# A change to a kernel

A Trainium2 kernel in raw Bass. Each change is traced through the code before it is run; then its result is given, and at the end why.

## The inputs

From the reference program:

~~~python
D_MODEL = 1024
BATCH = 1
SEQ = 512
DEPTH = 2
N_A = DEPTH // 2
N_B = DEPTH - N_A
H_A = 4
DK_A = D_MODEL // H_A
DV_A = 2 * DK_A
WIDTH_A = H_A * DV_A
CHUNK = 128
ROPE_BASE_A = 10000.0
H_B = 16
QK_NOPE = 128
QK_ROPE = 64
V_HEAD = 128
Q_LORA = 768
KV_LORA = 512
WIDTH_B = H_B * V_HEAD
Q_BLOCK = 128
ROPE_BASE_B = 10000.0
IN_A = H_A * DK_A * 2 + WIDTH_A + WIDTH_A
IN_B = Q_LORA + WIDTH_B
DEEPNORM_ALPHA = (2.0 * DEPTH) ** 0.25
DEEPNORM_BETA = (8.0 * DEPTH) ** -0.25
DEPTH_2 = 1
MIX_WIDTH = D_MODEL
POOL_WIDTH = MIX_WIDTH // 2
POOL_WINDOWS = (2, 4, 8, 16)
N_POOL_GROUPS = len(POOL_WINDOWS)
POOL_GROUP = POOL_WIDTH // N_POOL_GROUPS
NA_WIDTH = MIX_WIDTH - POOL_WIDTH
NA_HEAD_DIM = 64
NA_HEADS = NA_WIDTH // NA_HEAD_DIM
GRID_W = 64
WIN_ROWS = 8
WIN_COLS = 16
COL_BLOCK = 16
COL_BAND = 2 * WIN_COLS
N_COL_BLOCKS = GRID_W // COL_BLOCK
D_FF = 4 * D_MODEL
IN_WIDTH = POOL_WIDTH + 3 * NA_WIDTH
EPS = 1e-6
_drawn_inputs = setup_inputs
def setup_inputs(seed=0):
    out = dict(first_inputs(seed))
    for name, value in second_inputs(seed + 1).items():
        if name != "x":
            out[name + "_2"] = value
    return out
def setup_inputs(seed=0):
    import zlib
    import numpy as np
    out = dict(_drawn_inputs(seed))
    spreads = {}
    factors = {'b_q_norm': 8.0,
     'kv_norm': 8.0,
     'norm_mix_g_2': 4.723,
     'norm_mlp_g_2': 3.364,
     'final_g_2': 2.868}
    for name, (base, spread) in spreads.items():
        noise = np.random.default_rng([zlib.crc32(name.encode()), seed]).standard_normal(out[name].shape)
        drawn = base * np.exp(spread * noise) if base else spread * noise
        out[name] = __import__('jax').numpy.asarray(drawn.astype(out[name].dtype))
    for name, factor in factors.items():
        out[name] = (out[name] * factor).astype(out[name].dtype)
    return out
~~~

## The kernel

This version passes the check below. Parts that the changes do not touch are left out, as marked.

~~~python
from collections import namedtuple
from contextlib import ExitStack
import numpy as np
import concourse.bass as bass
from concourse import mybir
F32 = mybir.dt.float32
F32R = mybir.dt.float32r
BF16 = mybir.dt.bfloat16
ALU = mybir.AluOpType
ACT = mybir.ActivationFunctionType
AX = mybir.AxisListType.X
P = 128
SEQ = 512
# ... lines 14 to 20 left out
HA, DKA, DVA = 4, 256, 512
# ... lines 22 to 59 left out
PK = 4
# ... lines 61 to 70 left out
HALF = SEQ // 2
COL_CG, COL_QG, COL_PS = 0, KC, KC + KQ
COLS = COL_PS + 4
KT_AT = [0, 512, 896, 1152]
Q_ORDER = (3, 0, 2, 1)
TURNS = [(0, 3), (0, 0), (0, 2), (0, 1), (1, 3), (1, 2), (1, 1), (2, 3), (2, 2), (3, 3)]
TRI = 1280
LAST = ((0, 0), (1, 0), (0, 1), (2, 0), (2, 1), (3, 0), (3, 1))
SPLITS = 9
AQ, A_B11, AK, A_B21, A_B22, A_T1, A_T2, A_T3, A_T4 = range(9)
A_B12 = 9
A_PANEL = {AQ: 0, AK: 1, A_B11: 2, A_B21: 3, A_B12: 4, A_B22: 5}
BY_POOL = {AQ: 0, A_B11: 1, AK: 2, A_B21: 3, A_B22: 4}
BY_DVE = {A_T1: 0, A_T2: 1, A_T3: 2, A_T4: 3}
S_ORDER = (3, 2, 1, 0)
SUMS_AT = {(1, A_B11): (0,), (1, A_B22): (1, 2, 3), (2, A_B11): (4,), (2, A_B22): (5, 6), (3, A_B11): (7,)}
# ... lines 87 to 95 left out
        self.eng, self.sem, self.n, self.i, self.per = eng, sem, 0, 0, 0
# ... lines 97 to 106 left out
def program(nc, t, out):
    with ExitStack() as ctx:
# ... lines 109 to 113 left out
        def sem(name):
            return ctx.enter_context(nc.semaphore(name))
# ... lines 116 to 139 left out
        with ExitStack() as h:
            vs_b = sb("vs_b", [P, 2, 2, PK, HALF], F32R, h)
# ... lines 142 to 151 left out
        with ExitStack() as h:
# ... lines 153 to 159 left out
            gate = sb("gate", [P, TT, DVA], F32, h)
            s_hi = sb("s_hi", [P, TRI], F32R, h)
            s_lo = sb("s_lo", [P, TRI], F32R, h)
            decay = sb("decay", [P, SEQ], F32, h)
            rope_a = sb("rope_a", [P, 2, SEQ], F32, h)
            work = sb("work", [P, 4, SEQ], F32, h)
# ... lines 166 to 298 left out
        a_shi = sem("a_shi")
        a_slo = sem("a_slo")
# ... lines 301 to 306 left out
        a_m = sem("a_m")
# ... lines 308 to 313 left out
        b_cms = sem("b_cms")
        b_csd = sem("b_csd")
        b_crs = sem("b_crs")
        b_ctok = sem("b_ctok")
        b_ct = sem("b_ct")
        b_chi = sem("b_chi")
        b_clo = sem("b_clo")
        b_ql = sem("b_ql")
        b_qss = sem("b_qss")
        b_qms = sem("b_qms")
        b_qsd = sem("b_qsd")
        b_qrs = sem("b_qrs")
        b_qtok = sem("b_qtok")
        b_qtl = sem("b_qtl")
        b_qt = sem("b_qt")
        b_qhi = sem("b_qhi")
        b_qlo = sem("b_qlo")
        b_ktok = sem("b_ktok")
        b_kr = sem("b_kr")
        b_kr32 = sem("b_kr32")
        b_krhi = sem("b_krhi")
        b_krlo = sem("b_krlo")
        a_ld = (*landed, aux["ropeb"], aux["kr"])
# ... lines 337 to 342 stand in the diff
        m_qlo = sem("m_qlo")
        m_kv = sem("m_kv")
        m_kvhi = sem("m_kvhi")
        m_kvlo = sem("m_kvlo")
        m_s = sem("m_s")
        m_nb = sem("m_nb")
        m_exp = sem("m_exp")
        m_p = sem("m_p")
        m_t = sem("m_t")
        m_pthi = sem("m_pthi")
        m_ptlo = sem("m_ptlo")
        m_g = sem("m_g")
        m_th = sem("m_th")
        m_gt = sem("m_gt")
        m_o = sem("m_o")
        m_og = sem("m_og")
        l_mk = sem("l_mk")
        l_dup = sem("l_dup")
        l_w = sem("l_w")
        l_wl = sem("l_wl")
        l_v = sem("l_v")
        l_vt = sem("l_vt")
        l_u = sem("l_u")
# ... lines 366 to 477 left out
        ADD, SUB = ALU.add, ALU.subtract
# ... lines 479 to 486 left out
        A_STAGE = {AQ: 0, A_B22: 0, AK: 1, A_B12: 1, A_T3: 1, A_B11: 2, A_T1: 2, A_T2: 2, A_T4: 2, A_B21: 3}
        kept1 = grow[:, :].rearrange("p (a n) -> p a n", a=2)
        xt_k = xres[:, :, :].rearrange("p t (a n) -> p (t a) n", a=2)
        def a_staged(h, j):
            if j == A_B21:
                return (oT[:, 8:12, :] if h == 0 else gate[:, :, :]).rearrange("p a n -> p (a n)")
# ... lines 493 to 496 left out
        def a_operand(j):
            h, t = slice(0, HALF), slice(HALF, SEQ)
            return {A_B11: (xhi[:, 0:4, h], xlo[:, 0:4, h]), A_T1: (vs_a[:, 0, 0], vs_a[:, 0, 1]),
                    A_T2: (vs_a[:, 1, 0], vs_a[:, 1, 1]), A_T3: (vs_b[:, 0, 0], vs_b[:, 0, 1]),
                    A_B22: (vs_b[:, 1, 0], vs_b[:, 1, 1]), A_B21: (xhi[:, 4:8, h], xlo[:, 4:8, h]),
# ... lines 502 to 508 left out
        def _(sp):
# ... lines 510 to 516 left out
            for c, r in enumerate(FIRST_W):
# ... lines 518 to 523 left out
            for h in range(HA):
                if h == 0:
                    head_load(h, A_B11)
# ... lines 527 to 529 left out
                    head_load(h, AK)
                    head_load(h, A_B21)
                else:
                    sp.wait_ge(g_plo, 10 * h)
                    sp.wait_ge(g_sum, 3 + 4 * h - 1)
                    head_load(h, AQ)
                    sp.wait_ge(g_dlo, 8 * h - 2)
                    head_load(h, AK)
                    sp.wait_ge(g_dlo, 8 * h)
                    head_load(h, A_B11)
                sp.wait_ge(g_plo, 10 * h + 2)
                head_load(h, A_B22)
                if h:
                    sp.wait_ge(a_on, 4 * h)
                    head_load(h, A_B21)
# ... lines 545 to 554 left out
            sp.wait_ge(g_sum, 3 + 4 * HA - 1)
# ... lines 556 to 558 left out
            sp.wait_ge(a_m, 7 * HA)
# ... lines 560 to 620 left out
            def up_load(n):
# ... lines 622 to 629 left out
                to = up_set(n)[0]
                c, c2 = slice(512 * (i % 4), 512 * (i % 4) + 512), slice(1024 * (i % 2), 1024 * (i % 2) + 1024)
                if n % 2 == 0:
                    sp.dma_start(to[:, 0:512], t["usum"][0, i // 4, :, c]).then_inc(d_ld[(UA + n) % 3], 16)
                    sp.dma_start(to[:, 512:1536], t["w"][UP + 8 + i // 2, :, c2]).then_inc(d_ld[(UA + n) % 3], 16)
                else:
                    sp.dma_start(to[:, 0:512], t["w"][UP + 4 + i // 4, :, c]).then_inc(d_ld[(UA + n) % 3], 16)
                    sp.dma_start(to[:, 512:1024], t["usum"][1, i // 4, :, c]).then_inc(d_ld[(UA + n) % 3], 16)
# ... lines 638 to 650 left out
        def _(pool):
            def split_lo(p, width=PAN, n=0):
                for s in range(2):
# ... lines 654 to 656 left out
                    pool.tensor_tensor(lo[:, r], stage[p % 2][:, r], hi[:, r].bitcast(F32), ALU.subtract
                                       ).then_inc(w_lo, 1)
            def add_to_sum(st, i, g, src, copies, sums):
# ... lines 660 to 662 left out
                pool.dma_start(sum_panel(st, i, g), src, accum_op=ALU.add, max_dma_last_dim=8192).then_inc(t_sum, 16)
# ... lines 664 to 673 left out
            def up_sum(k, g):
                pool.wait_ge(t_copy, 16 * ((12, 20)[k] + 1))
                pool.dma_start(t["usum"][k, g, :, :], t["w"][UP + g, :, 0:PAN], accum_op=ALU.add, max_dma_last_dim=8192
                               ).then_inc(t_sum, 16)
            def weights_lo(st, d):
                hi, lo = seven_parts(st, d)
                for b in range(2):
                    r = slice(b * PAN // 2, (b + 1) * PAN // 2)
                    pool.wait_ge(d_thi, 2 * (st.at + d) + b + 1)
                    pool.tensor_tensor(lo[:, r], seven_stage(st, d)[:, r], hi[:, r].bitcast(F32), ALU.subtract
                                       ).then_inc(d_tlo, 1)
            def operand_lo(st, d):
                hi, lo = operand_parts(st, d)
                pool.wait_ge(d_shi, st.op + d + 1)
                pool.tensor_tensor(lo, operand(st, d), hi.bitcast(F32), ALU.subtract).then_inc(d_slo, 1)
            def head_lo(h, j):
                hi, lo = a_parts(h, j)
                for b in range(2):
                    r = slice(b * PAN // 2, (b + 1) * PAN // 2)
                    pool.wait_ge(g_hi, 2 * (SPLITS * h + j) + b + 1)
                    pool.tensor_tensor(lo[:, r], a_staged(h, j)[:, r], hi[:, r].bitcast(F32), ALU.subtract
                                       ).then_inc(g_plo, 1)
            for c, r in enumerate(FIRST_W):
# ... lines 697 to 705 stand in the diff
                            if i < 4:
                                sum_step(AO, i, (4, 8), 0)
                            else:
                                add_to_sum(AO, 1 if i < 6 else 3, i % 2, sum_panel(AO, 0 if i < 6 else 1, i % 2), 8,
                                           4 if i < 6 else 6)
            pool.wait_ge(g_plo, 10 * HA)
            pool.sem_inc(w_lo, 2 * B0 - 10 * HA)
            weights_lo(AO, 0)
            weights_lo(AO, 1)
            pool.wait_ge(t_sum, 16 * 8)
            pool.wait_ge(w_lo, 2 * (B0 + 1))
            for p in range(B0 + 1, M0 - 1):
                split_lo(p)
                up_sum(0, p - B0 - 1)
            split_lo(M0 - 1, PAN_R)
            up_sum(0, 3)
            for m in range(3 * PAIRS):
                split_lo(M0 + m, PANEL if m % 3 == 0 else PAN)
                if m < 3:
                    up_sum(1, m)
                elif m == 3:
                    up_sum(1, 3)
                if 3 <= m < 11:
# ... lines 729 to 736 left out
            def quarter(p, s):
                (hi, lo), r = parts(p), slice(s * PAN // 4, (s + 1) * PAN // 4)
                pool.wait_ge(w_hi, MORE + 2 * p + s // 2 + 1)
                last = pool.tensor_tensor(lo[:, r], stage[p % 2][:, r], hi[:, r].bitcast(F32), ALU.subtract)
                if s % 2:
                    last.then_inc(w_lo, 1)
            def band_lo(hp):
# ... lines 744 to 747 left out
                pool.tensor_tensor(nv_lo[:, b, :, :], nv[:, b, :, :], nv_hi[:, b, :, :].bitcast(F32), ALU.subtract
# ... lines 749 to 765 left out
            def up_lo(n, halves=(0, 1)):
                for b in halves:
# ... lines 768 to 770 left out
                    pool.tensor_tensor(lo[:, r], x[:, r], hi[:, r].bitcast(F32), ALU.subtract).then_inc(d_tlo, 1)
# ... lines 772 to 775 left out
            pool.tensor_tensor(up_s4, up_s2, up_x[:, 4:8, :], ALU.subtract).then_inc(d_sum, 2)
# ... lines 777 to 781 left out
        def _(pe):
# ... lines 783 to 860 left out
            def seven(st, d, blocks, dst=None, c0=0, c1=512, start=False):
                s_hi, s_lo = operand_parts(st, d)
# ... lines 863 to 865 left out
                for kk in range(PK):
                    if kk % 2 == 0:
                        pe.wait_ge(d_tlo, 2 * (st.at + d) + kk // 2 + 1)
                    for a in blocks:
                        r = slice(a * P, (a + 1) * P)
                        to = bank[st.banks[f][a]][:, c0:c1] if dst is None else dst
                        last = split_dots(pe, to, s_hi[:, kk, r], s_lo[:, kk, r], wh[:, kk, c0:c1], wl[:, kk, c0:c1],
# ... lines 873 to 891 left out
            def turned_product(h, j):
                wh, wl = [w.rearrange("p (k n) -> p k n", k=KX) for w in a_parts(h, j)]
                if h and j == AK:
                    pe.wait_ge(a_ot, 4 * h - 2)
                for m in range(2):
                    c = slice(m * P, (m + 1) * P)
                    for k in range(KX):
                        if m == 0 and k in (0, KX // 2):
                            head_need(h, j, k > 0)
                        last = split_dots(pe, (W if j == AQ else Y)[m][:, :], wh[:, k, c], wl[:, k, c], xhi[:, k, :],
                                          xlo[:, k, :], k == 0, k == KX - 1)
                    last.then_inc(a_qk, 1)
            def block_product(h, j, banks, onto=False):
# ... lines 905 to 913 left out
                last.then_inc(a_m, 1)
            X, W, Y, Z = bank[0:2], bank[2:4], bank[4:6], bank[6:8]
            def head(h):
                if h:
                    pe.wait_ge(a_c, 12 * h)
                block_product(h, A_B11, X)
                turned_product(h, AK)
                pe.wait_ge(a_k1, 2 * h + 2)
                block_product(h, A_B21, X, True)
                pe.wait_ge(a_q32, 4 * h + 3)
                if h == 0:
                    pe.wait_ge(vs_l, 1)
                block_product(h, A_B22, Y)
                pe.wait_ge(a_qklo, 4 * h + 4)
                if h:
                    pe.wait_ge(a_ot, 4 * h)
                for kt in S_ORDER:
                    for d in range(2):
                        r = slice(kt * P, (kt + 1) * P)
                        to = (W + Z)[kt][:, 0:SEQ - kt * P]
                        last = split_dots(pe, to, qk_hi[:, 2 + d, r], qk_lo[:, 2 + d, r],
                                          qk_hi[:, d, kt * P:], qk_lo[:, d, kt * P:], d == 0, d == 1)
                    last.then_inc(a_s, 1)
                pe.wait_ge(a_vlo, 4 * h + 2)
                if h == 0:
                    pe.wait_ge(vs_l, 2)
                block_product(h, A_T1, X)
                pe.wait_ge(a_dec, 4 * h + 2)
                if h == 0:
                    pe.wait_ge(vs_l, 3)
# ... lines 944 to 950 stand in the diff
                def inner(q, kts):
                    for kt in kts:
                        r = slice(KT_AT[kt] + (q - kt) * P, KT_AT[kt] + (q - kt + 1) * P)
                        last = split_dots(pe, B[q][:, :], s_hi[:, r], s_lo[:, r], v_hi[:, kt, :], v_lo[:, kt, :],
                                          kt == 0, kt == q)
                    if kt == q:
                        last.then_inc(a_o, 1)
                pe.wait_ge(a_slo, 4 * h + 4)
                pe.wait_ge(a_c, 12 * h + 6)
                inner(0, (0,))
                inner(1, (0, 1))
                inner(2, (0, 1))
                inner(3, (0, 1))
                pe.wait_ge(a_vlo, 4 * h + 3)
                inner(2, (2,))
                pe.wait_ge(a_vlo, 4 * h + 4)
                inner(3, (2, 3))
            def turn_head(h):
                pe.wait_ge(aux["const"], 48)
                pe.wait_ge(a_sc, 1 + 4 * h + 4)
                for j in range(VT):
                    for q in range(TT):
                        last = pe.transpose(B[j][:, q * P:(q + 1) * P], onorm[:, q, j * P:(j + 1) * P], ident[:, :])
# ... lines 974 to 990 left out
            for h in range(HA):
                head(h)
                if h + 1 < HA:
                    pe.wait_ge(a_gt, 4 * h + 4)
                    turned_product(h + 1, AQ)
# ... lines 996 to 1048 left out
            with pe.Fori(0, PAIRS // 2) as it:
                for s in range(2):
# ... lines 1051 to 1090 left out
                    def turn(e, i):
                        dst = [bank[1], bank[2], bank[3]] if e == 0 else [bank[2], bank[3], bank[4]]
                        kt, q = TURNS[i]
                        if i < 4:
                            pe.wait_ge(m_p, c(8, 4 * e + i + 1))
                        at = (q - kt) * P + (256 if kt == 3 else 0)
                        src = q * (q + 1) // 2 * P + kt * P
                        last = pe.transpose(dst[min(kt, 2)][:, at:at + P], prob[:, src:src + P], ident[:, :])
                        if i in (3, 6, 9):
                            last.then_inc(m_t, 1)
                    def attend(e, dst):
                        for kt in range(TT):
                            if kt < 3:
                                pe.wait_ge(m_ptlo, c(6, 3 * e + kt + 1))
                            r = slice(KT_AT[kt], KT_AT[kt] + SEQ - kt * P)
                            last = split_dots(pe, dst[:, kt * P:], vb_hi[:, kt, e * VH:(e + 1) * VH],
                                              vb_lo[:, kt, e * VH:(e + 1) * VH], pt_hi[:, r], pt_lo[:, r],
                                              kt == 0, kt == TT - 1)
# ... lines 1109 to 1326 left out
            for i in range(UPN):
                if i >= 2:
                    pe.wait_ge(u_r, i - 1)
                for k, f in enumerate(UP_TURN if i else UP_FIRST):
# ... lines 1331 to 1355 left out
        def _(act):
# ... lines 1357 to 1497 left out
            for c, x in enumerate(FIRST_X[0:3]):
                act.dma_start(xt_view[:, x, :], t["xT"][:, x, :]).then_inc(xt_ld[c], 16)
            for c, r in enumerate(FIRST_W):
# ... lines 1501 to 1508 left out
            X, W = bank[0:2], bank[2:4]
            def head_hi(h, j, ready, count):
                act.wait_ge(*ready)
                act.wait_ge(*count)
                for b in range(2):
                    r = slice(b * PAN // 2, (b + 1) * PAN // 2)
                    copy(a_parts(h, j)[0][:, r], a_staged(h, j)[:, r], g_hi)
            def operand_sum_hi(i, sums):
                act.wait_ge(vs_s, sums)
                src = (gate[:, 2:4, :], vs_2[:, :, :], gate[:, 0:2, :], onorm[:, 2:4, :])[i]
                copy((vs_a, vs_a, vs_b, vs_b)[i][:, i % 2, 0], src.rearrange("p t (a n) -> p (t a) n", a=2), vs_h)
            head_hi(0, A_B11, (a_ld[2], 16), (f_hi, 5))
            def head(h):
# ... lines 1522 to 1524 left out
                head_hi(h, AK, (a_ld[1], 32 * h + 16), (a_qk, 4 * h + 2))
                if h:
                    turned_out(h - 1)
                else:
                    head_hi(h, A_B21, (a_ld[3], 16), (a_m, 1))
                for m in range(2):
                    act.wait_ge(a_q32, 4 * h + (m + 1))
                    copy(qk_hi[:, m, :], work[:, m % 2 * 2, :], a_qkhi)
                if h == 0:
                    operand_sum_hi(3, 3)
                else:
                    head_hi(h, A_B21, (a_ld[3], 16 * h + 16), (a_m, 7 * h + 1))
                for a in range(2):
                    act.wait_ge(a_m, 7 * h + 1)
                    copy(kept1[:, a, :], X[a][:, :], a_k1)
                if h == 0:
                    operand_sum_hi(0, 3)
                    operand_sum_hi(1, 3)
                    operand_sum_hi(2, 4)
                head_hi(h, A_B22, (a_ld[0], 32 * h + 32), (a_qk, 4 * h + 4))
                for m in range(2, 4):
                    act.wait_ge(a_q32, 4 * h + (m + 1))
                    copy(qk_hi[:, m, :], work[:, m % 2 * 2, :], a_qkhi)
                for q in range(2):
                    act.wait_ge(a_m, 7 * h + 2)
# ... lines 1550 to 1556 stand in the diff
                    copy(s_hi[:, KT_AT[kt]:KT_AT[kt] + SEQ - kt * P], work[:, kt, 0:SEQ - kt * P], a_shi)
                if h == HA - 1:
# ... lines 1559 to 1565 stand in the diff
                def tanh(q):
                    if q < 2:
                        act.wait_ge(a_c, 12 * h + 9 + q)
                    else:
                        act.wait_ge(a_gt, 4 * h + q - 1)
                    act.activation(W[q % 2][:, :], gate[:, q, :], ACT.Tanh, scale=0.5).then_inc(a_th, 1)
                if h + 1 < HA:
                    head_hi(h + 1, AQ, (a_ld[0], 32 * h + 48), (a_m, 7 * h + 6))
                else:
                    act.wait_ge(a_m, 7 * h + 6)
                    weights_hi(AO, 0)
                    act.dma_start(xres[:, :, :], t["x"]).then_inc(aux["x"], 16)
                for q in range(TT):
                    tanh(q)
                for q in range(2, TT):
                    act.wait_ge(a_c, 12 * h + 9 + q)
                    copy(v_hi[:, q, :], kept1[:, q - 2, :], a_vhi)
                if h + 1 < HA:
                    head_hi(h + 1, A_B11, (a_ld[2], 16 * h + 32), (a_m, 7 * h + 7))
                else:
                    act.wait_ge(a_m, 7 * HA)
                    weights_hi(AO, 1)
                    operand_hi(AO, 2)
# ... lines 1589 to 1596 left out
                    act.wait_ge(a_t, 4 * h + j + 1)
                    copy(oT[:, 4 * h + j, :], B[j][:, :], a_ot)
            for h in range(HA):
                head(h)
            act.wait_ge(a_o, 4 * HA)
            act.dma_start(rows[:, :, :], t["ln"][0]).then_inc(aux["rows"], 16)
            for d in range(3, 14):
                if d == 3:
                    turned_out(HA - 1)
                rounded(AO, d)
            act.activation(eps[:, 2:3], eps[:, 0:1], ACT.Sqrt)
            norms(0, ln=0, scratch=gate[:, :, :].rearrange("p (t a) n -> p t (a n)", a=2), round_=1, next_panel=B0,
                  free=d_pe, free1=d_pe, done=AO.at + 13)
            act.wait_ge(n_x, TT)
            act.dma_start(wkr[:, :], t["wkr"]).then_inc(aux["kr"], 16)
            act.dma_start(mask[:, :], t["mask"]).then_inc(aux["kr"], 16)
            act.dma_start(rope_b[:, :, :], t["rope_b"]).then_inc(aux["ropeb"], 16)
            split_hi(B0 + 2, d_pe, AO.at + 14)
            act.wait_ge(aux["kr"], 16 * HA + 32)
            copy(wkr_hi[:, :], wkr[:, :], b_w)
            for q in range(TT):
                act.wait_ge(b_c, q + 1)
                act.activation(c_tok[:, q, :], E[q][:, :], ACT.Square, accum_out=small[:, 3, q:q + 1]
                               ).then_inc(b_css, 1)
            act.wait_ge(b_cms, 4 + 1)
            act.activation(small[:, 1, 0:TT], small[:, 0, 0:TT], ACT.Sqrt).then_inc(b_csd, 1)
            act.wait_ge(b_crs, 4 + 1)
            for q in range(TT):
                copy(c_tok[:, q, :], E[q][:, :], b_ctok, small[:, 2, q:q + 1])
            split_hi(B0 + 3, b_c, TT)
            for j in range(KC):
                act.wait_ge(b_ct, j + 1)
                copy(c_hi[:, j, :], E[j][:, :], b_chi, cols[:, COL_CG + j:COL_CG + j + 1])
            split_hi(B0 + 4, half_done, 2, PAN_R)
            for q in range(TT):
                act.wait_ge(b_ql, q + 1)
                act.activation(q_tok[:, q, 0:512], O[q][:, :], ACT.Square, accum_out=small[:, 3, 4 + q:5 + q]
                               ).then_inc(b_qss, 1)
            split_hi(M0, b_ql, TT, PANEL)
            for q in range(TT):
                act.wait_ge(b_ql, TT + q + 1)
                act.activation(q_tok[:, q, 512:768], E[q][:, 0:256], ACT.Square, accum_out=small[:, 3, q:q + 1]
                               ).then_inc(b_qss, 1)
                act.wait_ge(b_qms, q + 1)
                act.activation(small[:, 1, 4 + q:5 + q], small[:, 0, 4 + q:5 + q], ACT.Sqrt).then_inc(b_qsd, 1)
                act.wait_ge(b_qrs, q + 1)
                copy(q_tok[:, q, 0:512], O[q][:, :], b_qtok, small[:, 2, 4 + q:5 + q])
            for j in range(KQ):
                act.wait_ge(b_qt, j + 1)
                copy(ql_hi[:, j, :], bank[j][:, :], b_qhi, cols[:, COL_QG + j:COL_QG + j + 1])
            def pairs(it, last=False):
                for s in range(2):
                    n = 6 * it
# ... lines 1650 to 1674 left out
                    def exps(e):
                        for i, q in enumerate(Q_ORDER):
# ... lines 1677 to 1948 left out
        def _(dve):
            own = Own(dve, dv)
            def lo_of(dst, src, hi, signal):
                dve.tensor_tensor(dst, src, hi.bitcast(F32), ALU.subtract).then_inc(signal, 1)
            def lo_scaled(dst, src, scale, hi, signal):
                dve.scalar_tensor_tensor(out=dst, in0=src, scalar=scale, in1=hi.bitcast(F32), op0=ALU.mult,
                                         op1=ALU.subtract).then_inc(signal, 1)
            def combine(st, d):
                f, g = divmod(d, st.dq)
                a11, a21 = first_half(st, g)
                a12, a22 = second_half(st, g)
                x = combined(g)
                if f == 1:
                    ins = dve.tensor_tensor(x, a11, a21, ALU.subtract)
                elif f == 2:
                    ins = dve.tensor_tensor(a21, a22, a21, ALU.subtract)
                elif f == 3:
                    ins = dve.tensor_tensor(x, x, a22, ALU.add)
                elif f == 5:
                    ins = dve.tensor_tensor(x, x, a12, ALU.subtract)
# ... lines 1969 to 1971 left out
            def operand_lo(st, d):
                hi, lo = operand_parts(st, d)
                dve.wait_ge(d_shi, st.op + d + 1)
                lo_of(lo, operand(st, d), hi, d_slo)
            def remainders(st, d):
                operand_lo(st, d)
                for b in range(2):
                    r = slice(b * PAN // 2, (b + 1) * PAN // 2)
                    dve.wait_ge(d_thi, 2 * (st.at + d) + b + 1)
                    lo_of(seven_parts(st, d)[1][:, r], seven_stage(st, d)[:, r], seven_parts(st, d)[0][:, r], d_tlo)
# ... lines 1982 to 2049 left out
            def up_lo(n):
                for b, r in enumerate(up_halves(n)):
                    dve.wait_ge(d_thi, 2 * (UA + n) + b + 1)
                    x, hi, lo = up_set(n)
                    lo_of(lo[:, r], x[:, r], hi[:, r], d_tlo)
            def norms(ln=None, rms=None, gb=None, centred=None, result=None, round_=None, panel=None):
                def panel_lo():
                    hi, lo = parts(panel)
                    for s in range(2):
                        r = slice(s * PAN // 2, (s + 1) * PAN // 2)
                        dve.wait_ge(w_hi, MORE + 2 * panel + s + 1)
                        lo_of(lo[:, r], stage[panel % 2][:, r], hi[:, r], w_lo)
                def gather(q):
                    if ln is None:
                        for c in range(2):
# ... lines 2065 to 2067 left out
                            if c == 0:
                                own.mark(dve.tensor_tensor(xres[:, q, w], xres[:, q, w], y, ALU.add))
                            else:
                                own.settle()
                                dve.tensor_tensor(xres[:, q, w], xres[:, q, w], y, ALU.add).then_inc(n_x, 1)
# ... lines 2073 to 2087 left out
                    dve.tensor_scalar(small[:, 0, q:q + 1], mv[:, q, 0:1], mv[:, q, 1:2], -1.0 / DM, ALU.add,
                                      ALU.mult).then_inc(n_mu, 1)
                def centre(q):
                    dve.wait_ge(n_mu, TT * ln + q + 1)
                    own.mark(dve.scalar_tensor_tensor(out=centred[:, q, :], in0=xres[:, q, :],
                                                      scalar=small[:, 0, q:q + 1], in1=gb[:, 0, :], op0=ALU.add,
                                                      op1=ALU.mult))
                def shift(q):
# ... lines 2096 to 2098 left out
                    dve.scalar_tensor_tensor(out=xres[:, q, :], in0=centred[:, q, :], scalar=small[:, 2, q:q + 1],
                                             in1=gb[:, 1, :], op0=ALU.mult, op1=ALU.add).then_inc(n_x, 1)
# ... lines 2101 to 2106 left out
                def transposed(q):
                    for c in range(2):
                        dve.wait_ge(xt_hi, KX * round_ + (2 * q + c + 1 if round_ < 3 else 4 * q + 2 * c + 2))
                        lo_of(xlo[:, 4 * c:4 * c + 4, q * P:(q + 1) * P],
                              bank[2 * q + c][:, :].rearrange("p (k n) -> p k n", k=4),
                              xhi[:, 4 * c:4 * c + 4, q * P:(q + 1) * P], xt_lo)
                def second_lo(q):
                    dve.wait_ge(xt_hi, 3 * KX + (9, 11)[q - 2])
                    lo_of(xlo[:, 4:8, q * P:(q + 1) * P], bank[2 * q + 1][:, :].rearrange("p (k n) -> p k n", k=4),
                          xhi[:, 4:8, q * P:(q + 1) * P], xt_lo)
                def sum_lo(f, src, count):
                    dve.wait_ge(xt_hi, 3 * KX + count)
                    hi, lo = up_operand(f)
                    lo_of(lo, src, hi, xt_lo)
# ... lines 2121 to 2129 left out
                def s3(q):
                    dve.wait_ge(xt_hi, 3 * KX + (10, 12)[q - 2])
                    block_sum(up_s3, q, up_x[:, 0:4, (q - 2) * P:(q - 1) * P], turned(q, 0), SUB)
                def s2(q, done):
                    dve.wait_ge(xt_hi, 3 * KX + (9, 11)[q - 2])
                    block_sum(up_s2, q, turned(q, 1), up_s3[:, :, (q - 2) * P:(q - 1) * P], ADD, done)
                if ln is None:
# ... lines 2137 to 2148 left out
                    s3(2)
                    s2(2, 1)
                    second_lo(3)
                    s3(3)
                    s2(3, 3)
# ... lines 2154 to 2210 left out
            for k in range(KX):
                dve.wait_ge(xt_hi, k + 1)
                lo_of(xlo[:, k, :], xt_view[:, k, :], xhi[:, k, :], xt_lo)
            A, B, E, O = bank[0:4], bank[4:8], bank[0::2], bank[1::2]
            dve.wait_ge(aux["const"], 48)
            cos, sin = rope_a[:, 0, :], rope_a[:, 1, :]
            X, W, Y, Z = bank[0:2], bank[2:4], bank[4:6], bank[6:8]
            def rope(h, a):
                b0, b1 = [b[:, :] for b in (W, Y)[a]]
                dve.wait_ge(a_qk, 4 * h + (2 * a + 2))
                if a:
                    dve.wait_ge(a_qklo, 4 * h + 2)
                own.mark(dve.tensor_tensor(work[:, 0, :], b0, cos, ALU.mult))
                own.mark(dve.tensor_tensor(work[:, 1, :], b1, sin, ALU.mult))
                own.mark(dve.tensor_tensor(work[:, 2, :], b1, cos, ALU.mult))
                own.mark(dve.tensor_tensor(work[:, 3, :], b0, sin, ALU.mult))
                own.settle()
                dve.tensor_tensor(work[:, 0, :], work[:, 0, :], work[:, 1, :], ALU.subtract).then_inc(a_q32, 1)
                dve.tensor_tensor(work[:, 2, :], work[:, 2, :], work[:, 3, :], ALU.add).then_inc(a_q32, 1)
            def rope_lo(h, a):
                for m in range(2):
                    dve.wait_ge(a_qkhi, 4 * h + (2 * a + m + 1))
                    lo_of(qk_lo[:, 2 * a + m, :], work[:, 2 * m, :], qk_hi[:, 2 * a + m, :], a_qklo)
            def head_lo(h, j, b):
                hi, lo = a_parts(h, j)
# ... lines 2236 to 2251 stand in the diff
                src = (gate[:, 2:4, :], vs_2[:, :, :], gate[:, 0:2, :], onorm[:, 2:4, :])[i]
                dve.wait_ge(vs_h, n + 1)
                lo_of(to[:, 1], src.rearrange("p t (a n) -> p (t a) n", a=2), to[:, 0], vs_l)
            def decays(h, i):
                kt = S_ORDER[i]
                w = SEQ - kt * P
                dve.wait_ge(a_s, 4 * h + i + 1)
                dve.tensor_tensor(work[:, kt, 0:w], (W + Z)[kt][:, 0:w], decay[:, 0:w], ALU.mult).then_inc(a_dec, 1)
            def head(h):
                s0, s1, s2 = a_stage[2], a_stage[1], a_stage[0]
                def gates(q):
                    dve.wait_ge(a_th, 4 * h + q + 1)
                    dve.scalar_tensor_tensor(out=gate[:, q, :], in0=W[q % 2][:, :], scalar=1.0, in1=gate[:, q, :],
                                             op0=ALU.add, op1=ALU.mult).then_inc(a_gt, 1)
                def v_low(q, src):
                    dve.wait_ge(a_vhi, 4 * h + q + 1)
                    lo_of(v_lo[:, q, :], src, v_hi[:, q, :], a_vlo)
                def t1():
                    dve.wait_ge(a_ld[1], 32 * h + 32)
                    dve.wait_ge(g_plo, 10 * h + 4)
                    dve.tensor_tensor(s0, s1, s0, ALU.subtract).then_inc(g_sum, 1)
# ... lines 2273 to 2278 stand in the diff
                    for b in range(2):
                        r = slice(b * PAN // 2, (b + 1) * PAN // 2)
                        dve.wait_ge(g_hi, 2 * (SPLITS * h + j) + b + 1)
                        lo_of(lo[:, r], a_staged(h, j)[:, r], hi[:, r], g_plo)
# ... lines 2283 to 2304 stand in the diff
                    rope(h, 1)
                    plain_lo(A_B22)
                    rope_lo(h, 1)
                    for q in range(2):
                        v_low(q, X[q][:, :])
                    both(A_T1)
                dve.wait_ge(g_dlo, 8 * h + 2)
                dve.tensor_tensor(s0, s2, s0, ALU.subtract).then_inc(g_sum, 1)
                dve.wait_ge(aux["decay"], 16 * h + 16)
# ... lines 2314 to 2329 stand in the diff
                both(A_T3)
                dve.wait_ge(a_k1, 2 * h + 2)
                dve.wait_ge(a_m, 7 * h + 5)
                for a in range(2):
                    dve.tensor_tensor(kept1[:, a, :], kept1[:, a, :], Z[a][:, :], ALU.add).then_inc(a_c, 1)
                for a in range(2):
                    dve.wait_ge(a_c, 12 * h + a + 1)
# ... lines 2337 to 2342 stand in the diff
                dve.wait_ge(a_m, 7 * h + 6)
                for a in range(2):
                    dve.tensor_tensor(kept1[:, a, :], kept1[:, a, :], W[a][:, :], ALU.add).then_inc(a_c, 1)
                for a in range(2):
                    dve.tensor_tensor(gate[:, 2 + a, :], gate[:, 2 + a, :], W[a][:, :], ALU.add).then_inc(a_c, 1)
                gates(0)
                gates(1)
                dve.wait_ge(a_m, 7 * h + 7)
                for a in range(2):
                    dve.wait_ge(a_c, 12 * h + a + 7)
                    dve.tensor_tensor(kept1[:, a, :], kept1[:, a, :], X[a][:, :], ALU.add).then_inc(a_c, 1)
                for q in range(2, TT):
                    dve.wait_ge(a_c, 12 * h + 9 + q)
                    v_low(q, kept1[:, q - 2, :])
                if h == HA - 1:
                    operand_lo(AO, 0)
                    operand_lo(AO, 1)
                    combine(AO, 2)
                gates(2)
                gates(3)
                for q in range(TT):
                    dve.wait_ge(a_o, 4 * h + (q + 1))
                    own.mark(dve.bn_stats(stat[:, q, 0, :], B[q][:, :]))
# ... lines 2366 to 2370 left out
                dve.tensor_scalar(small[:, 0, 0:TT], mv[:, :, 1], LN_EPS, 4.0, ALU.add, ALU.mult).then_inc(a_var, 1)
# ... lines 2372 to 2374 left out
                for q in range(TT):
                    dve.scalar_tensor_tensor(out=onorm[:, q, :], in0=B[q][:, :], scalar=mv[:, q, 0:1],
                                             in1=gate[:, q, :], op0=ALU.subtract, op1=ALU.mult).then_inc(a_on, 1)
# ... lines 2378 to 2393 left out
            lo_of(wkr_lo[:, :], wkr[:, :], wkr_hi[:, :], b_wl)
            dve.wait_ge(b_css, TT)
            dve.tensor_scalar(small[:, 0, 0:TT], small[:, 3, 0:TT], 1.0 / KVLORA, RMS_EPS, ALU.mult, ALU.add
                              ).then_inc(b_cms, 1)
            dve.wait_ge(b_csd, 1)
            dve.reciprocal(small[:, 2, 0:TT], small[:, 1, 0:TT]).then_inc(b_crs, 1)
            dve.wait_ge(aux["ropeb"], 16 * HA + 16)
            def rotate(src, signal):
# ... lines 2402 to 2407 left out
                dve.tensor_tensor(rtmp[:, 0, :], rtmp[:, 0, :], rtmp[:, 1, :], ALU.add).then_inc(signal, 1)
# ... lines 2409 to 2411 left out
            for q in range(TT):
                dve.wait_ge(b_qss, TT + q + 1)
                own.mark(dve.tensor_tensor(small[:, 0, 4 + q:5 + q], small[:, 3, 4 + q:5 + q], small[:, 3, q:q + 1],
                                           ALU.add))
                own.settle()
                dve.tensor_scalar(small[:, 0, 4 + q:5 + q], small[:, 0, 4 + q:5 + q], 1.0 / QLORA, RMS_EPS, ALU.mult,
                                  ALU.add).then_inc(b_qms, 1)
# ... lines 2419 to 2433 left out
            for e in range(2):
                f, other = (slice(ROPE * x, ROPE * x + ROPE) for x in (e, 1 - e))
                lo_of(kr_lo[f, e, :], rtmp[f, 0, :], kr_hi[f, :], b_krlo)
                dve.memset(kr_lo[other, e, :].bitcast(F32), 0.0).then_inc(b_krlo, 1)
            dve.wait_ge(b_krlo, 4)
            def pairs(it, last=False):
                for s in range(2):
# ... lines 2441 to 2445 left out
                    lo_of(qn_lo[:, 0, :], bank[4][:, :], qn_hi[:, 0, :], m_qlo)
                    for e in range(2):
                        f, other = (slice(ROPE * x, ROPE * x + ROPE) for x in (e, 1 - e))
                        dve.wait_ge(m_qhi, c(4, e + 2))
                        lo_of(qr[other, e, :], rtmp[f, 0, :], qr[f, e, :], m_qlo)
                    dve.wait_ge(m_qhi, c(4, 4))
                    lo_of(qn_lo[:, 1, :], bank[5][:, :], qn_hi[:, 1, :], m_qlo)
                    for m in range(2):
                        dve.wait_ge(m_kvhi, c(4, m + 1))
                        lo_of(kn_lo[:, m, :], bank[m][:, :], kn_hi[:, m, :], m_kvlo)
                    for m in range(2):
                        dve.wait_ge(m_kvhi, c(4, m + 3))
                        lo_of(vb_lo[:, 2 * m:2 * m + 2, :].rearrange("p t n -> p (t n)"), bank[2 + m][:, :],
                              vb_hi[:, 2 * m:2 * m + 2, :].rearrange("p t n -> p (t n)"), m_kvlo)
                    def softmax(e):
                        for i, q in enumerate(Q_ORDER):
# ... lines 2462 to 2464 left out
                            if q == 0:
                                own.mark(dve.tensor_tensor(q0sum[:, :], bank[4][:, P:2 * P], added, ALU.add))
# ... lines 2467 to 2469 left out
                            dve.tensor_tensor_reduce(bank[4 + q][:, 0:w], bank[4 + q][:, 0:w], added,
                                                     scale=-SCALE_B, scalar=-MASKED, op0=ALU.add, op1=ALU.min,
                                                     accum_out=sm[:, 1, x:x + 1]).then_inc(m_nb, 1)
                        for i, q in enumerate(Q_ORDER):
# ... lines 2474 to 2480 left out
                    def turned(e, b):
                        r = slice((0, 512, 896)[b], (512, 896, 1280)[b])
                        dve.wait_ge(m_pthi, c(6, 3 * e + b + 1))
                        lo_of(pt_lo[:, r], bank[1 + e + b][:, 0:r.stop - r.start], pt_hi[:, r], m_ptlo)
                    def gates(m):
                        dve.wait_ge(m_th, c(2, m + 1))
                        dve.scalar_tensor_tensor(out=gt[:, m, :], in0=gt[:, m, :], scalar=1.0, in1=bank[0][:, :],
                                                 op0=ALU.add, op1=ALU.mult).then_inc(m_gt, 1)
# ... lines 2489 to 2526 left out
            lo_of(wp_lo[:, :, :], wp[:, :, :], wp_hi[:, :, :], l_wl)
# ... lines 2528 to 2533 left out
            def pooled(g, first=0, last=4):
# ... lines 2535 to 2538 left out
                for level in range(g + 1):
# ... lines 2540 to 2544 left out
                    if first <= level < last:
                        own.mark(dve.tensor_tensor(dst[:, lo:hi], src[:, lo - back:hi - back],
                                                   src[:, lo + ahead:hi + ahead], ALU.add))
# ... lines 2548 to 2554 left out
                dve.scalar_tensor_tensor(out=win[:, 0, 0:SEQ], in0=dst[:, PAD:PAD + SEQ], scalar=1.0 / WINDOWS[g],
                                         in1=u, op0=ALU.mult, op1=ALU.subtract).then_inc(l_pool, 1)
            def pooled_lo(g):
                dve.wait_ge(l_phi, g + 1)
                lo_of(pool_lo[:, :], win[:, 0, 0:SEQ], pool_hi[:, :], l_plo)
            def queries(hp):
                z = nz[hp % 2]
                for e in range(2):
                    f, other = (slice(DHN * x, DHN * x + DHN) for x in (e, 1 - e))
                    dve.wait_ge(l_qhi, 4 * hp + e + 1)
                    lo_of(by_block(z[other, 0, e, :]), from_rows(bank[0][f, :]), by_block(z[f, 0, e, :]), l_qlo)
# ... lines 2566 to 2578 left out
            def turned(m):
# ... lines 2580 to 2582 left out
                lo_of(npt_lo[:, m % 2, :], bank[6 + m % 2][:, :], npt_hi[:, m % 2, :], e_tlo)
            def mixed_lo(kk):
                dve.wait_ge(ar_h, kk + 1)
                hi, lo = mixed_hl[kk]
                lo_of(lo, mixed_in[kk], hi, ar_l)
            def row_lo(p, s):
                (hi, lo), r = parts(p), slice(s * PAN // 4, (s + 1) * PAN // 4)
                dve.wait_ge(w_hi, MORE + 2 * p + s // 2 + 1)
                last = dve.tensor_tensor(lo[:, r], stage[p % 2][:, r], hi[:, r].bitcast(F32), ALU.subtract)
# ... lines 2592 to 2601 left out
            for i in range(NS + 2):
                if i < NS:
# ... lines 2604 to 2608 left out
                    for e in range(2):
                        s = bank[4 + i % 2][:, e * 256:(e + 1) * 256].rearrange("p (r c) -> p r c", r=ROWS)
                        dve.tensor_tensor_reduce(s, s, bias[:, 2 * hp + e, :, at:at + BAND], scale=-1.0,
                                                 scalar=-MASKED, op0=ALU.add, op1=ALU.min,
# ... lines 2613 to 2702 left out
            dve.tensor_tensor(xres[:, q, 0:512], xres[:, q, 0:512], bank[DN.banks[6][1]][:, :], ALU.add).then_inc(n_x, 1)
            dve.wait_ge(n_x, 4 * TT)
            dve.wait_ge(d_end, 5)
            dve.tensor_tensor(xres[:, q, 256:512], xres[:, q, 256:512], bank[0][:, 0:256], ALU.add).then_inc(n_x, 1)
            dve.wait_ge(r_ss, 3 * TT + 1)
            own.mark(dve.tensor_scalar(small[:, 0, 0:1], small[:, 3, 0:1], small[:, 3, 1:2], 1.0 / DM, ALU.add, ALU.mult))
            own.settle()
            dve.tensor_scalar(small[:, 0, 0:1], small[:, 0, 0:1], RMS_EPS, None, ALU.add).then_inc(z_g, 1)
# ... lines 2711 to 2720 left out
def kernel(**inputs):
# ... lines 2722 to 2800 left out
    for g, wd in enumerate(WINDOWS):
# ... lines 2802 to 2819 left out
~~~

## The check

Each version is built for the chip and then run in the instruction-level simulator with its race detector on. The run must end, and the outputs must be finite and agree with the reference within bounds. A version can fail by a data race, a semaphore race, a deadlock, NaN or inf, wrong values, a read of memory that it has not written, or a refusal by the build. The simulator fills memory that was never written with NaN and refuses most reads of bytes that still belong to an earlier tile.

## Change 1, to the kernel above

~~~diff
--- before.py
+++ after.py
@@ -337,6 +337,7 @@
         g_hi, g_plo, g_dlo, g_sum = w_hi, w_lo, b_wl, f_lo
         a_sc, a_c, a_k1 = zeros, b_kr, b_krhi
         vs_s, vs_h, vs_l = b_w, b_cms, b_crs
+        vs_third = sem("vs_third")
         m_q = sem("m_q")
         m_qr32 = sem("m_qr32")
         m_qhi = sem("m_qhi")
@@ -697,9 +698,12 @@
                 pool.wait_ge(f_hi, c + 1)
                 pool.tensor_tensor(wlo[0][:, r], stage[0][:, r], whi[0][:, r].bitcast(F32), ALU.subtract
                                    ).then_inc(g_plo if c >= 3 else f_lo, 1)
+            pool.wait_ge(vs_h, 4)
+            pool.tensor_tensor(vs_b[:, 0, 1], gate[:, 0:2, :].rearrange("p t (a n) -> p (t a) n", a=2),
+                               vs_b[:, 0, 0].bitcast(F32), ALU.subtract).then_inc(vs_third, 1)
             for h in range(HA):
                 for j in BY_POOL:
-                    if (h, j) not in ((0, AQ), (0, A_B21)) and j != A_B22:
+                    if h and j != A_B22:
                         head_lo(h, j)
                     if j in (A_B22, A_B11):
                         for i in SUMS_AT.get((h, j), ()):
@@ -944,7 +948,7 @@
                 block_product(h, A_T2, Z)
                 pe.wait_ge(a_dec, 4 * h + 4)
                 if h == 0:
-                    pe.wait_ge(vs_l, 4)
+                    pe.wait_ge(vs_third, 1)
                 block_product(h, A_T3, W)
                 pe.wait_ge(a_c, 12 * h + 4)
                 block_product(h, A_T4, X)
@@ -1550,7 +1554,7 @@
                     copy(v_hi[:, q, :], X[q][:, :], a_vhi)
                 head_hi(h, A_T1, (g_sum, 3 + 4 * h + 1), (a_m, 7 * h + 2))
                 copy_step(h, 0)
-                head_hi(h, A_T2, (g_sum, 3 + 4 * h + 3), (a_m, 7 * h + 3))
+                head_hi(h, A_T2, (g_sum, 3 + 4 * h + (3 if h else 2)), (a_m, 7 * h + 3))
                 copy_step(h, 1)
                 for i, kt in enumerate(S_ORDER):
                     act.wait_ge(a_dec, 4 * h + i + 1)
@@ -1559,7 +1563,7 @@
                     act.wait_ge(a_ot, 4 * h)
                     operand_hi(AO, 0)
                     operand_hi(AO, 1)
-                head_hi(h, A_T3, (g_sum, 3 + 4 * h + 2), (a_m, 7 * h + 4))
+                head_hi(h, A_T3, (g_sum, 3 + 4 * h + (2 if h else 3)), (a_m, 7 * h + 4))
                 copy_step(h, 2)
                 head_hi(h, A_T4, (g_sum, 3 + 4 * h + 4), (a_m, 7 * h + 5))
                 copy_step(h, 3)
@@ -2236,16 +2240,15 @@
                 r = slice(b * PAN // 2, (b + 1) * PAN // 2)
                 dve.wait_ge(g_hi, 2 * (SPLITS * h + j) + b + 1)
                 lo_of(lo[:, r], a_staged(h, j)[:, r], hi[:, r], g_dlo)
-            def operand_sums():
+            def operand_sum(i):
                 s1, s3, s2, s4 = [x.rearrange("p t (a n) -> p (t a) n", a=2) for x in (
                     gate[:, 2:4, :], gate[:, 0:2, :], vs_2[:, :, :], onorm[:, 2:4, :])]
                 a11, a12, a21, a22 = (xt_k[:, k:k + 4, r] for r in (slice(0, HALF), slice(HALF, SEQ)) for k in (0, 4))
-                dve.tensor_tensor(s1, a21, a22, ALU.add).then_inc(vs_s, 1)
-                dve.wait_ge(vs_s, 1)
-                dve.tensor_tensor(s2, s1, a11, ALU.subtract).then_inc(vs_s, 1)
-                dve.wait_ge(vs_s, 2)
-                dve.tensor_tensor(s4, a12, s2, ALU.subtract).then_inc(vs_s, 1)
-                dve.tensor_tensor(s3, a11, a21, ALU.subtract).then_inc(vs_s, 1)
+                if i in (2, 4):
+                    dve.wait_ge(vs_s, i // 2)
+                to, x, y, op = ((s1, a21, a22, ALU.add), (s2, s1, a11, ALU.subtract), (s3, a11, a21, ALU.subtract),
+                                (s4, a12, s2, ALU.subtract))[i - 1]
+                dve.tensor_tensor(to, x, y, op).then_inc(vs_s, 1)
             def operand_sum_lo(n):
                 i = (3, 0, 1, 2)[n]
                 to = (vs_a, vs_a, vs_b, vs_b)[i][:, i % 2]
@@ -2273,6 +2276,12 @@
                 def t3():
                     dve.wait_ge(a_ld[0], 32 * h + 32)
                     dve.tensor_tensor(s1, s2, s1, ALU.subtract).then_inc(g_sum, 1)
+                def scores_lo():
+                    for i, kt in enumerate(S_ORDER):
+                        w = SEQ - kt * P
+                        dve.wait_ge(a_shi, 4 * h + i + 1)
+                        lo_of(s_lo[:, KT_AT[kt]:KT_AT[kt] + w], work[:, kt, 0:w],
+                              s_hi[:, KT_AT[kt]:KT_AT[kt] + w], a_slo)
                 def plain_lo(j):
                     dve.wait_ge(g_plo, 10 * h + 2 * BY_POOL[j])
                     hi, lo = a_parts(h, j)
@@ -2283,22 +2292,28 @@
                 def both(j):
                     for b in range(2):
                         head_lo(h, j, b)
-                rope(h, 0)
                 if h == 0:
-                    operand_sums()
+                    operand_sum(1)
+                    plain_lo(A_B11)
+                    operand_sum(2)
+                    plain_lo(AK)
+                    rope(h, 0)
+                    operand_sum(4)
+                    operand_sum(3)
                     plain_lo(A_B21)
                     operand_sum_lo(0)
                     rope_lo(h, 0)
+                    operand_sum_lo(1)
                     rope(h, 1)
                     plain_lo(A_B22)
                     rope_lo(h, 1)
                     for q in range(2):
                         v_low(q, X[q][:, :])
                     t1()
-                    operand_sum_lo(1)
+                    operand_sum_lo(2)
                     both(A_T1)
-                    t3()
                 else:
+                    rope(h, 0)
                     rope_lo(h, 0)
                     t1()
                     t3()
@@ -2314,16 +2329,12 @@
                 dve.wait_ge(a_qklo, 4 * h + 4)
                 for i in range(TT):
                     decays(h, i)
-                if h == 0:
-                    operand_sum_lo(2)
-                dve.wait_ge(g_sum, 3 + 4 * h + 3)
+                dve.wait_ge(g_sum, 3 + 4 * h + (3 if h else 2))
                 both(A_T2)
                 if h == 0:
-                    operand_sum_lo(3)
-                for i, kt in enumerate(S_ORDER):
-                    w = SEQ - kt * P
-                    dve.wait_ge(a_shi, 4 * h + i + 1)
-                    lo_of(s_lo[:, KT_AT[kt]:KT_AT[kt] + w], work[:, kt, 0:w], s_hi[:, KT_AT[kt]:KT_AT[kt] + w], a_slo)
+                    t3()
+                else:
+                    scores_lo()
                 dve.wait_ge(a_ld[3], 16 * h + 16)
                 dve.wait_ge(g_dlo, 8 * h + 4)
                 dve.tensor_tensor(s0, a_staged(h, A_B21), s0, ALU.subtract).then_inc(g_sum, 1)
@@ -2337,6 +2348,8 @@
                     dve.tensor_tensor(gate[:, 2 + a, :], kept1[:, a, :], X[a][:, :], ALU.add).then_inc(a_c, 1)
                 dve.wait_ge(g_sum, 3 + 4 * h + 4)
                 both(A_T4)
+                if h == 0:
+                    scores_lo()
                 for a in range(2):
                     dve.wait_ge(a_c, 12 * h + a + 3)
                     dve.tensor_tensor(gate[:, a, :], gate[:, 2 + a, :], Y[a][:, :], ALU.add).then_inc(a_c, 1)
~~~

### Trace

1. The hunks in order.
- Hunk 1 creates semaphore `vs_third`.
- Hunk 2 has Pool wait `vs_h` 4, read `gate[:, 0:2, :]` and `vs_b[:, 0, 0]`, write `vs_b[:, 0, 1]` and increment `vs_third`. Pool also drops its head 0 remainders.
- Hunk 3 has PE wait `vs_third` 1 before `A_T3`, in place of `vs_l` 4.
- Hunks 4 and 5 swap the `g_sum` counts of `A_T2` and `A_T3` on ACT for head 0.
- Hunk 6 splits `operand_sums` into `operand_sum(i)`, on `gate`, `vs_2`, `onorm` and `vs_s`.
- Hunk 7 adds `scores_lo` (`work`, `s_hi`, `s_lo`, `a_slo`).
- Hunk 8 reorders DVE's head 0 and gives it `plain_lo(A_B11)` and `plain_lo(AK)`.
- Hunk 9 drops `operand_sum_lo(3)` and moves `t3` after `both(A_T2)`.
- Hunk 10 runs `scores_lo` after `both(A_T4)` for head 0.

2. Does `g_plo` still count correctly in head 0? Pool's `FIRST_W` loop raises it for c >= 3. With ACT's `(f_hi, 5)` that is c = 3 and 4, so the count is 2. DVE's `plain_lo(A_B11)` waits `2 * BY_POOL[A_B11]` = 2 and takes it to 4. `AK` waits 4 and gives 6, `A_B21` waits 6 and gives 8, and `A_B22` waits 8 and gives 10. Head 1 on Pool first needs `g_hi` 19, from ACT's `head_hi(1, AQ)` after `a_m` 6. The total of 10 per head stands, so `pool.wait_ge(g_plo, 10 * HA)` is reachable.

3. Can DVE's early `plain_lo(AK)` form a cycle? It needs `g_hi` 5 and 6. ACT issues those after `a_qk` 2, which comes from the AQ product and is the same count that `rope(0, 0)` needs. PE's B11 product needs only `g_plo` work that DVE does first. ACT's B21 rounding waits `a_m` 1, given by that B11 product. No cycle.

4. Do the four sums match their waits? `operand_sum(1)` makes `vs_s` 1. Sum 2 waits 1 and makes 2. Sum 4 waits 2 and makes 3. Sum 3 makes 4. ACT rounds `onorm` (s4) at 3, `gate[:, 2:4]` and `vs_2` at 3, and `gate[:, 0:2]` (s3) at 4. All are covered. The declaration of `vs_2` is left out, so nothing is charged to its earlier write.

5. Are the panel sums in order? `g_sum` starts at 3. `t1` gives 4, the T2 sum 5, `t3` 6 and the T4 sum 7. ACT in head 0 waits 4 for T1, 3 + 2 = 5 for T2, 3 + 3 = 6 for T3 and 7 for T4. SP's AQ reload for head 1 overwrites stage 0 after `g_sum` 3 + 4 - 1 = 6. Both panel sums that read `s2`, the T2 sum and `t3`, are done by 6. `t3` overwrites `s1` after `t1` read it, and `g_hi` for T1 already implies `g_sum` 4. `g_dlo` still runs T1, T2, T3, T4. This closes.

6. Does moving `scores_lo` starve anyone? PE waits `a_slo` 4 only after issuing T4. DVE's `both(A_T4)` needs ACT, which needs `a_m` 5 (T2). ACT's `s_hi` copies need only `a_dec`. `work` is not rewritten before the next `rope`, later on the same queue. This closes.

7. Is the new Pool subtraction legal and fed? All operands are in SBUF and the F32/F32R types match the other remainders, so the PSUM ban on Pool does not apply. `vs_h` 4 follows ACT's copies for i = 3, 0, 1, 2, so `vs_b[:, 0, 0]` is written. PE's `vs_third` wait covers `vs_b[:, 0, 1]` before T3.

8. Who next writes `gate[:, 0:2, :]`, which Pool reads? DVE does, late in head 0: `dve.tensor_tensor(gate[:, a, :], gate[:, 2 + a, :], Y[a][:, :], ALU.add).then_inc(a_c, 1)` for a = 0, 1. Previously the read was DVE's own `operand_sum_lo(3)`. Now it sits on another engine and needs an edge.
The only signal of Pool's read is `vs_third`, whose only waiter is PE before `block_product(h, A_T3, W)`. Products count B11 1, B21 2, B22 3, T1 4, T2 5, T3 6, so the edge first shows in `a_m` 6.
DVE's waits before the gate write are:
- `a_m` 7h + 5, given by T2;
- `g_hi` up to 18 for T4, and ACT's T4 rounding waits `(g_sum, 7)` and `(a_m, 5)`;
- `a_shi`, which comes from ACT's copies after `a_dec`;
- `a_c` 3 and 4, which are DVE's own.

DVE's `dve.wait_ge(a_m, 7 * h + 6)` stands after the gate writes. Pool signals nothing else to DVE in that stretch. `copy_step` is left out, but its visible role is weight copies on ACT, and head 0 has no entry in `SUMS_AT`. No printed edge orders Pool's read before DVE's write. The Trainium skill's overview calls engines independent processors and unsynchronised concurrent access a hazard. This is a read/write conflict on `gate[:, 0:2]`, likely benign in time but unordered.

9. Is ACT's read of the same bytes covered now that DVE waits only `vs_h` 3? The copy for i = 2 precedes ACT's B22, T1 and later roundings on its strict FIFO queue, and DVE waits their `g_hi` counts. It closes, so only Pool's read is loose.

10. Does dropping an increment of `vs_l` matter? `vs_l` is `b_crs`. DVE now calls `operand_sum_lo` for 0, 1 and 2, so it ends at 3. PE waits 1, 2 and 3, which are met. Later `dve.reciprocal(...).then_inc(b_crs, 1)` makes 4, but ACT has `act.wait_ge(b_crs, 4 + 1)`. That wait is for 5, unchanged by the diff, and no printed line supplies the missing one. ACT would stop before `b_ctok`, and the kernel would hang there. `vs_h` still ends at 4, so `b_cms` 5 is met.

11. Weighing. Two faults stand. The unordered pair on `gate[:, 0:2]` lies in head 0, and its missing edge is independent of timing. The hang at `b_crs` is also certain, but comes after all four heads and the output projection. A detector that follows semaphore order meets the gate pair first. One that only looks at overlap in time would let it by and leave the hang. The forecast is a data race, with deadlock as the alternative.

Verdict before the run: it fails with a data race (chance of passing: 2 in 100).

### Result

The version failed with a data race.

~~~text
RaceCondition: Single-core race (core 0)
WRITE(gate) without proper synchronization with prior op READ(gate) which is Pool instruction #11, but this WRITE is only synchronized with Pool instructions through #10.
Prior Instruction I-575 :  PL TensorTensor wait:S[b_cms]>=4 out=[dt.float32r@vs_b_set+1024:[[4096, 128], [1, 1024]]] in=[dt.float32@gate_set:[[2048, 128], [1, 1024]], dt.float32@vs_b_set:[[4096, 128], [1, 1024]]] op=AluOpType.subtract  update:S[vs_third]++1
Current Instruction I-9990 : DVE TensorTensor wait:S[b_kr]>=3 out=[dt.float32@gate_set:[[2048, 128], [1, 512]]] in=[dt.float32@gate_set+1024:[[2048, 128], [1, 512]], dt.float32@bank4_set:[[512, 128], [1, 512]]] op=AluOpType.add  update:S[b_kr]++1
~~~

## Trying a fix

Step 8 found this: I-575 is Pool's read of `gate[:, 0:2, :]`, and I-9990 is DVE's write after `b_kr` 3, without a wait on `vs_third`. DVE needs that wait before this write. Step 10's shortage also needs mending: `b_crs` reaches 4, while ACT waits for 5.

~~~diff
--- before.py
+++ after.py
@@ -2351,4 +2351,5 @@
                 if h == 0:
                     scores_lo()
+                    dve.wait_ge(vs_third, 1)
                 for a in range(2):
                     dve.wait_ge(a_c, 12 * h + a + 3)
@@ -2410,5 +2411,5 @@
                               ).then_inc(b_cms, 1)
             dve.wait_ge(b_csd, 1)
-            dve.reciprocal(small[:, 2, 0:TT], small[:, 1, 0:TT]).then_inc(b_crs, 1)
+            dve.reciprocal(small[:, 2, 0:TT], small[:, 1, 0:TT]).then_inc(b_crs, 2)
             dve.wait_ge(aux["ropeb"], 16 * HA + 16)
             def rotate(src, signal):
~~~

The wait on `vs_third` orders Pool's read before DVE's write. Pool needs only `vs_h` 4, which ACT gives before rounding `A_B22`, so no cycle appears. The reciprocal's increment of 2 takes `b_crs` from 3 to 5, keeping the old total for any left-out wait. The main risk is a second race hidden by the first, for instance around `vs_2`, whose declaration is left out. That weighs less than the two closed faults. Chance of passing: 85 in 100.

The patched version passed the check.

The run confirms that the version with both edits passes in the simulator; the patched version was not run on a chip. The wait cures the race, a direct edge from Pool's read to DVE's write. The wait was never run without the increment of 2, so the hang that this increment addresses is unproven by a run. The patch keeps the whole change and gives up only DVE's freedom to pass an unfinished Pool read. Lowering ACT's `act.wait_ge(b_crs, 4 + 1)` was another place to mend.

## Why change 1 failed

A read of bytes that another engine overwrites needs an edge from the read's completion to that write. The message demands it, and the Trainium skill's overview calls unsynchronised access by two engines a real hazard. Before the change, DVE made the read itself in `operand_sum_lo(3)`, ahead of its own later write and with waits between them. If Pool were late, it could read overwritten values.

The trace in hindsight. The forecast was right, and step 8 decided it. It names both instructions and the `a_m` 5 against 6 gap.
Its list "DVE's waits before the gate write are" is incomplete: it omits `a_k1` 2, `a_ld[3]` 16, `g_dlo` 4, `g_sum` 7 and `a_c` 1 and 2, among others. None of these printed waits depends on `vs_third`.
Step 2's count of 2 rests on the left-out `FIRST_W`, inferred from `(f_hi, 5)`. Step 8's role for `copy_step` is a guess, and its "likely benign in time" was not run.
Step 10's count of 4 against a wait for 5 holds on the printed lines. Step 11 goes too far in calling that hang certain: a left-out line could also raise `b_crs`, and the hang itself was not run. The result settles the doubt over the `gate` edge.

To carry over. When a change moves a read from the engine that later overwrites the bytes to another engine, check that the new reader's signal reaches the overwriting engine before that write. Recount later waits on any reused semaphore that loses an increment.
